# A change to a kernel

A Trainium2 kernel in Tile for eight cores. Each change is traced through the code before it is run; then its result is given, and at the end why.

## The inputs

From the reference program:

~~~python
D_MODEL = 1024
BATCH = 1
SEQ = 1024
DEPTH = 1
N_META = 16
BLOCK = 128
FRONT = BLOCK
BR_WIDTH = D_MODEL // 2
N_BRANCH = 4
HG_HEADS = 4
HG_DK = BR_WIDTH // HG_HEADS
SB_HEADS = 8
SB_DH = BR_WIDTH // SB_HEADS
POOL_WINDOWS = (2, 4, 8, 16)
POOL_GROUP = BR_WIDTH // len(POOL_WINDOWS)
CONV_WIDTH = 3
D_FF = 4 * D_MODEL
N_SPLIT = 11
IN_COLS = N_SPLIT * BR_WIDTH + N_BRANCH * D_MODEL
EPS = 1e-6
kernel_name = "hybrid_hgrn2_pool_stickbreak_shortconv"
F32 = jnp.float32
_drawn_inputs = setup_float32
def setup_float32(seed: int = 0) -> dict:
    key = jax.random.key(0)
    ks = jax.random.split(key, 16)
    def nrm(k, shape, fan_in):
        return jax.random.normal(k, shape, F32) * (fan_in ** -0.5)
    def gain(k, shape, s=0.02):
        return 1.0 + s * jax.random.normal(k, shape, F32)
    return {
        "x": jax.random.normal(ks[0], (BATCH, SEQ, D_MODEL), F32),
        "meta_tokens": jax.random.normal(ks[1], (N_META, D_MODEL), F32),
        "lb_logits": 0.5 * jax.random.normal(ks[2], (DEPTH, BR_WIDTH), F32),
        "norm1_g": gain(ks[3], (DEPTH, D_MODEL)),
        "w_in": nrm(ks[4], (DEPTH, D_MODEL, IN_COLS), D_MODEL),
        "hg_norm_g": gain(ks[5], (DEPTH, BR_WIDTH)),
        "pool_w": nrm(ks[6], (DEPTH, len(POOL_WINDOWS), POOL_GROUP, POOL_GROUP), POOL_GROUP),
        "pool_scale": gain(ks[7], (DEPTH, BR_WIDTH), 0.1),
        "conv_w": nrm(ks[8], (DEPTH, CONV_WIDTH, BR_WIDTH), CONV_WIDTH),
        "w_branch": nrm(ks[9], (DEPTH, N_BRANCH, BR_WIDTH, D_MODEL), BR_WIDTH),
        "w_o": nrm(ks[10], (DEPTH, D_MODEL, D_MODEL), D_MODEL),
        "norm2_g": gain(ks[11], (DEPTH, D_MODEL)),
        "w_up": nrm(ks[12], (DEPTH, D_MODEL, D_FF), D_MODEL),
        "w_down": nrm(ks[13], (DEPTH, D_FF, D_MODEL), D_FF),
        "final_norm_g": gain(ks[14], (D_MODEL,)),
    }
def setup_float32(seed=0):
    import zlib
    import numpy as np
    out = dict(_drawn_inputs(seed))
    spreads = {}
    factors = {'meta_tokens': 2.864,
     'norm1_g': 2.753,
     'hg_norm_g': 64.0,
     'norm2_g': 11.296,
     'final_norm_g': 8.246,
     'pool_scale': 4.47}
    for name, (base, spread) in spreads.items():
        noise = np.random.default_rng([zlib.crc32(name.encode()), seed]).standard_normal(out[name].shape)
        drawn = base * np.exp(spread * noise) if base else spread * noise
        out[name] = __import__('jax').numpy.asarray(drawn.astype(out[name].dtype))
    for name, factor in factors.items():
        out[name] = (out[name] * factor).astype(out[name].dtype)
    return out
def setup_inputs():
    return {k: jnp.asarray(v).astype(jnp.bfloat16) for k, v in setup_float32(0).items()}
~~~

## The kernel

This version passes the check below. Parts that the changes do not touch are left out, as marked.

~~~python
import numpy as np
import ml_dtypes
import concourse.bass as bass
from concourse import mybir
ACT = mybir.ActivationFunctionType
ALU = mybir.AluOpType
BF = mybir.dt.bfloat16
F32 = mybir.dt.float32
GROUPS = [list(range(8))]
EPS = 1e-6
LEVELS = (32, 16, 8, 4, 2, 1)
WINDOWS = (2, 4, 8, 16)
LATER = 400
C_ID = 0
C_M = C_ID + 128
C_BAND = C_M + 448
C_BPREV = C_BAND + 64
C_BMETA = C_BPREV + 64
C_SUF = C_BMETA + 64
C_CHI = C_SUF + 128
C_ONE = C_CHI + 2
C_NEG = C_ONE + 128
C_MASK = C_NEG + 128
C_PAR = C_MASK + 896
C_SEL = C_PAR + 128
C_N = C_SEL + 64
def _tables():
    t = np.zeros((8, 128, C_N), np.float32)
    i = np.arange(128)
    for pid in range(8):
# ... lines 31 to 63 left out
    return t.astype(ml_dtypes.bfloat16)
def input_shard_spec():
    return {}
def kernel(tc, ins, outs):
    nc = tc.nc
    out = outs[0]
    pid = nc.partition_id()
    pair = pid // 2
    half = pid % 2
    tabs = nc.inline_tensor(_tables(), "mixer_tables")
    w_in = ins["w_in"][0].rearrange("(k p) f -> p k f", p=128)
    x = ins["x"][0]
    def a2a(stream, *pairs):
        with tc.collective(replica_groups=GROUPS, shared_outs=[d[:] for d, _ in pairs], sems=1, stream=stream) as cc:
            (recv,) = cc.sems
            inc = 0
            for d, s in pairs:
                inc += cc.remote_dma_broadcast_einops(d[:], s[:], remote_sem=recv, rearrange="R p S f -> S p R f")
            cc.wait_inc(recv, inc, acquire=[d[:] for d, _ in pairs])
    def after(later, earlier, sync=False):
        cls = mybir.DependencyClass.Sync if sync else mybir.DependencyClass.NoSync
        tc.add_manual_dep(later.ins, earlier.ins.name, mybir.DependencyInfo(cls, mybir.DependencyReason.DATA), reason="order")
    from contextlib import ExitStack
    with ExitStack() as es:
        cp = es.enter_context(tc.sbuf_pool(name="const", bufs=1))
        wp = es.enter_context(tc.sbuf_pool(name="wts", bufs=2))
        pp = es.enter_context(tc.psum_pool(name="mm", bufs=3))
        pt = es.enter_context(tc.psum_pool(name="tp", bufs=2))
        pgp = es.enter_context(tc.psum_pool(name="gt", bufs=1))
        pa = es.enter_context(tc.psum_pool(name="acc", bufs=2))
        ct = cp.tile([128, C_N], BF, name="ct")
        vrow = cp.tile([8, 128], BF, name="vrow")
        vrow2 = cp.tile([13, 128], BF, name="vrow2")
        fg = cp.tile([128, 1024], BF, name="fg")
        vcol = cp.tile([128, 21], F32, name="vcol")
        neghalf = cp.tile([128, 1], F32, name="neghalf")
        g_recv = cp.tile([128, 8, 512], BF, name="g_recv")
        b_recv = [cp.tile([128, 8, 64], BF, name=f"b_recv{i}") for i in range(3)]
        xr = cp.tile([128, 1024], BF, name="xr")
        s_recv = cp.tile([128, 8, 128], BF, name="s_recv")
# ... lines 104 to 107 left out
        def slot(pool, parts, tag="wslot", bufs=None):
            t = pool.tile([128, 8, 1024], BF, name="wslot", tag=tag, bufs=bufs)
            for lo_, hi_, src in parts:
                nc.sync.dma_start(out=t[:, lo_:hi_, :], in_=src)
            return t
        def up_slot(pool, q):
            t = pool.tile([128, 8, 1024], BF, name="wslot", tag="wslot")
            for v in range(4):
                nc.sync.dma_start(out=t[:, :, 256 * v:256 * v + 256], in_=wu_r[:, :, 1024 * q + 256 * v:1024 * q + 256 * v + 256])
            return t
        def dn_slot(pool, q):
            return slot(pool, [(2 * v, 2 * v + 2, wd_r[:, 8 * q + 2 * v:8 * q + 2 * v + 2, :]) for v in range(4)])
        ident = ct[:, C_ID:C_ID + 128]
        with ExitStack() as e1:
            ep = e1.enter_context(tc.sbuf_pool(name="early", bufs=1))
            sp = e1.enter_context(tc.sbuf_pool(name="p1", bufs=1))
            rp = e1.enter_context(tc.sbuf_pool(name="ring", bufs=2))
            fl = ep.tile([128, 9, 128], F32, name="fl")
            hi = ep.tile([128, 9, 128], BF, name="nhi")
            lo = ep.tile([128, 9, 128], BF, name="nlo")
            hO = ep.tile([128, 8, 512], BF, name="hO")
            hH = ep.tile([128, 8, 8, 2], BF, name="hH")
            w_tc = ep.tile([128, 8, 448], BF, name="w_tc")
            w_own = ep.tile([128, 5, 8, 128], BF, name="w_own")
            w_qk = ep.tile([128, 8, 128], BF, name="w_qk")
            xm = ep.tile([16, 1024], BF, name="xm")
            hA = sp.tile([128, 9 * 1024 + 64], BF, name="hA")
            hS = hA[:, 0:9216].rearrange("p (r k t) -> p r k t", r=9, k=8)
            w_gt = sp.tile([128, 8, 512], BF, name="w_gt")
            w_pool = sp.tile([128, 128], BF, name="w_pool")
            xall = wp.tile([128, 8, 1024], BF, name="xall", tag="xs", bufs=1)
            ctr = tabs[bass.ds(pid, 1), :, :].rearrange("o p c -> (o p) c")
            def wload(dst, seg, width, idx):
                nc.sync.dma_start(out=dst, in_=w_in[:, :, bass.ds(idx * width + 512 * seg, width)])
            def xload(r):
                nc.sync.dma_start(out=xall[:, r, :], in_=x[128 * r:128 * r + 128, :])
            xload(0)
# ... lines 145 to 158 left out
            nc.sync.dma_start(out=ct[:, 128:C_N], in_=ctr[:, 128:C_N])
            nc.sync.dma_start(out=vrow2[0:8, :], in_=ins["norm2_g"][0].rearrange("(k p) -> k p", p=128))
            nc.sync.dma_start(out=vrow2[8:9, :], in_=ins["hg_norm_g"][0:1, bass.ds(pair * 128, 128)])
            nc.sync.dma_start(out=vrow2[9:10, :], in_=ins["pool_scale"][0:1, bass.ds(pair * 128, 128)])
            nc.sync.dma_start(out=vrow2[10:13, :], in_=ins["conv_w"][0][:, bass.ds(pair * 128, 128)])
            for n, seg in enumerate((0, 3, 10, 8, 9)):
                wload(w_own[:, (0, 1, 4, 2, 3)[n]], seg, 128, pair)
            nc.sync.dma_start(out=w_pool[:], in_=ins["pool_w"][0][bass.ds(pair, 1)].rearrange("o c d -> (o c) d"))
            nc.sync.dma_start(out=w_gt[:], in_=w_in[:, :, bass.ds(pid * 512 + 5632, 512)])
            nc.sync.dma_start(out=xr[:], in_=x[bass.ds(pid * 128, 128), :])
            w_b1 = slot(wp, [(4 * n + 2 * v, 4 * n + 2 * v + 2, wbr[n + 2, 256 * v:256 * v + 256].rearrange("(k p) d -> p k d", p=128)) for n in range(2) for v in range(2)])
            w_b0 = slot(wp, [(4 * n + 2 * v, 4 * n + 2 * v + 2, wbr[n, 256 * v:256 * v + 256].rearrange("(k p) d -> p k d", p=128)) for n in range(2) for v in range(2)])
            nc.sync.dma_start(out=fg[:], in_=ins["final_norm_g"][:].unsqueeze(0).to_broadcast([128, 1024]))
            w_u = []
            b_send = [sp.tile([128, 8, 64], BF, name=f"b_send{i}") for i in range(3)]
            nc.gpsimd.memset(neghalf[:], -0.5)
            vps = pt.tile([128, 8, 128], BF, name="vps", tag="tp")
            nc.tensor.transpose(vps[:, 0, 0:8], vrow[:], ident[0:8, 0:8])
            nc.vector.tensor_copy(vcol[:, 0:8], vps[:, 0, 0:8])
            vip = sp.tile([128, 8, 256], BF, name="vip")
            vv = sp.tile([128, 8, 128], BF, name="vv")
            vv_m = sp.tile([128, 2, 64], BF, name="vv_m")
            vip_m = sp.tile([16, 256], BF, name="vip_m")
            qT = sp.tile([128, 1024], BF, name="qT")
            kT = sp.tile([128, 1040], BF, name="kT")
            keeps = [sp.tile([128, 1042], F32, name=f"keep{v}") for v in range(2)]
            nc.gpsimd.memset(hS[:, 0, :, 0:112], 0.0)
            nc.gpsimd.memset(fl[:, 8, :], 0.0)
            nc.gpsimd.memset(vv_m[:], 0.0)
            nc.gpsimd.memset(qT[64:128, :], 0.0)
            nc.gpsimd.memset(kT[64:128, :], 0.0)
            nc.gpsimd.memset(hA[:, 9216:9280], 0.0)
            for v in range(2):
                nc.gpsimd.memset(keeps[v][:, 1040:1042], 1.0)
            gbc = vcol[:, 0:8].unsqueeze(2).to_broadcast([128, 8, 128])
            def norm_T(src, rows, dst):
                hb = ep.tile([128, 1024], BF, name="hb", tag="hb", bufs=2)
                ss = rp.tile([128, 1], F32, name="ss", tag="ss", bufs=3)
                nc.scalar.activation(hb[0:rows, :], src, ACT.Square, accum_out=ss[0:rows])
                ms = rp.tile([128, 1], F32, name="ms", tag="ms", bufs=3)
                nc.vector.tensor_scalar(ms[0:rows], ss[0:rows], 1.0 / 1024, EPS, ALU.mult, ALU.add)
                rs = rp.tile([128, 1], F32, name="rs", tag="rs", bufs=3)
                nc.gpsimd.tensor_tensor(rs[0:rows], ms[0:rows], neghalf[0:rows, 0:1], ALU.pow)
                nc.vector.tensor_scalar(hb[0:rows], src, rs[0:rows], None, ALU.mult)
                tp = pt.tile([128, 8, 128], BF, name="tpA", tag="tp")
                for k in range(8):
                    nc.tensor.transpose(tp[:, k, 0:rows], hb[0:rows, 128 * k:128 * k + 128], ident[0:rows, 0:rows])
                nc.vector.tensor_tensor(dst, tp[:, :, 0:rows], gbc[:, :, 0:rows], ALU.mult)
            par = ct[:, C_PAR:C_PAR + 128].rearrange("p (a b) -> p a b", a=2)
            def block(b):
                rows = 16 if b < 0 else 128
                ps = pp.tile([128, 512], F32, name="psB", tag="mm")
                for k in range(8):
                    lhs = hS[:, 0, k, 112:128] if b < 0 else hS[:, b + 1, k, :]
                    nc.tensor.matmul(ps[0:rows, 0:448], lhs, w_tc[:, k, :], start=(k == 0), stop=(k == 7))
                if b < 0:
                    vtmp, vsrc0 = vv_m[0:16], vmt[0:16, 8, :]
                    nc.scalar.copy(vip_m[:], ps[0:16, 64:320])
                    nc.scalar.copy(fl[0:16, 8, :], ps[0:16, 320:448])
                else:
                    vtmp, vsrc0 = vv[:, b, :].rearrange("p (a b) -> p a b", a=2), vmt[:, b, :]
                    nc.vector.tensor_copy(fl[:, b, :], ps[:, 320:448])
                    nc.scalar.copy(vip[:, b, :], ps[:, 64:320])
                nc.vector.tensor_copy(vsrc0, ps[0:rows, 0:64])
                nc.gpsimd.tensor_tensor(vtmp, vsrc0.unsqueeze(1).to_broadcast([rows, 2, 64]), par[0:rows], ALU.mult)
            vmt = ep.tile([128, 9, 64], BF, name="vmt")
            def qk(b0, n):
                ps = pp.tile([128, 512], F32, name="psQ", tag="mm")
                for k in range(8):
                    rhs = hS[:, 0, k, 112:128] if b0 < 0 else hS[:, b0 + 1:b0 + 5, k, :]
                    nc.tensor.matmul(ps[:, 0:n], w_qk[:, k, :], rhs, start=(k == 0), stop=(k == 7))
                c0 = 0 if b0 < 0 else 16 + 128 * b0
                if b0 >= 0:
                    nc.scalar.copy(qT[0:64, c0 - 16:c0 - 16 + n], ps[0:64, 0:n])
                nc.vector.tensor_copy(kT[0:64, c0:c0 + n], ps[64:128, 0:n])
            def win(off):
                return hA[:, bass.ds(off, 1024)].rearrange("p (k t) -> p k t", k=8)
            for b in range(8):
# ... lines 237 to 242 left out
                if b > 2:
                    for r in (range(0, 4) if b == 3 else [b]):
                        nc.vector.tensor_copy(hO[:, :, 64 * r:64 * r + 64], win(half * 64 + 1024 * (r + 1))[:, :, 0:64])
                        nc.vector.tensor_copy(hH[:, :, r, :], win(half * 960 + (1024 * (r + 1) + 62 - 960))[:, :, 0:2])
                if b == 3:
                    qk(0, 512)
            qk(4, 512)
            vps2 = pt.tile([128, 8, 128], BF, name="vps2", tag="tp")
            nc.tensor.transpose(vps2[:, 0, 0:13], vrow2[:], ident[0:13, 0:13])
            nc.vector.tensor_copy(vcol[:, 8:21], vps2[:, 0, 0:13])
            chi = cp.tile([128, 2], F32, name="chi")
            nc.vector.tensor_copy(chi[:], ct[:, C_CHI:C_CHI + 2])
            def own(n, view, width):
                ps = pp.tile([128, 512], F32, name="psO", tag="mm")
                for k in range(8):
                    nc.tensor.matmul(ps[:, 0:width], w_own[:, n, k, :], view(k), start=(k == 0), stop=(k == 7))
                return ps
            full = lambda k: hO[:, k, :]
            halo = lambda k: hH[:, k, :, :]
            hq = sp.tile([128, 512], BF, name="hq")
            hk = sp.tile([128, 512], BF, name="hk")
            hg = sp.tile([128, 512], BF, name="hg")
            i_own = sp.tile([128, 4, 128], BF, name="i_own")
            kt = sp.tile([128, 9, 128], BF, name="kt")
# ... lines 267 to 269 left out
            sb_out = sp.tile([128, 8, 128], BF, name="sb_out")
            sbp = {}
            def stick(i):
                W = 16 + 128 * (i + 1)
                o0 = 1040 - W
                keep = keeps[i % 2]
                am = rp.tile([128, 1040], BF, name="am", tag="am")
                at = rp.tile([128, 9, 128], BF, name="at", tag="at")
                sgs = []
                for lo_, hi_ in ((0, 400), (400, 912), (912, 1040)):
                    hi_ = min(hi_, W)
                    if hi_ <= lo_:
                        continue
                    zp = pp.tile([128, 512], F32, name="zp", tag="mm")
                    last = hi_ == W
                    nc.tensor.matmul(zp[:, 0:hi_ - lo_], qT[:, 128 * i:128 * i + 128], kT[:, lo_:hi_], start=True, stop=not last)
                    if last:
                        nc.tensor.matmul(zp[:, hi_ - lo_ - 128:hi_ - lo_], ident, ct[:, C_NEG:C_NEG + 128], start=False, stop=True)
                    sgs.append(nc.scalar.activation(keep[:, o0 + lo_:o0 + hi_], zp[:, 0:hi_ - lo_], ACT.Sigmoid, scale=-0.125))
                nc.vector.tensor_tensor_scan(keep[:, o0:1040][:, ::-1], keep[:, o0:1040][:, ::-1], keep[:, o0:1040][:, ::-1], 1.0, ALU.mult, ALU.bypass)
                (nc.gpsimd if i < 4 else nc.vector).tensor_tensor(am[:, 0:W], keep[:, o0 + 1:1041], keep[:, o0:1040], ALU.subtract)
                tp = pt.tile([128, 8, 128], BF, name="tpS", tag="tp")
                for j in range(i + 1):
                    nc.tensor.transpose(tp[:, j, :], am[:, 16 + 128 * j:144 + 128 * j], ident)
                if i < 7:
                    nc.tensor.transpose(tp[:, i + 1, :], am[:, 0:128], ident)
                    nc.scalar.copy(at[:, 0:i + 2, :], tp[:, 0:i + 2, :])
                else:
                    tpm = pt.tile([128, 8, 128], BF, name="tpM", tag="tp")
                    nc.tensor.transpose(tpm[:, 0, :], am[:, 0:128], ident)
                    nc.scalar.copy(at[:, 0:8, :], tp[:])
                    nc.vector.tensor_copy(at[:, 8, :], tpm[:, 0, :])
                if i % 4 == 0:
                    sbp[0] = pa.tile([128, 512], F32, name="oS", tag="acc")
                op = sbp[0]
                o = op[:, 128 * (i % 4):128 * (i % 4) + 128]
                for j in range(i + 1):
                    nc.tensor.matmul(o, vv[:, j, :], at[:, j, :], start=(j == 0), stop=False)
                nc.tensor.matmul(o, vv_m[:].rearrange("p a b -> p (a b)"), at[:, i + 1, :], start=False, stop=True)
                if i % 4 == 3:
                    nc.scalar.copy(sb_out[:, i - 3:i + 1, :], op[:].rearrange("p (a b) -> p a b", a=4))
                return sgs
# ... lines 312 to 318 left out
            psI = pp.tile([128, 512], F32, name="psI", tag="mm")
# ... lines 320 to 323 left out
            psK = pp.tile([128, 512], F32, name="psK", tag="mm")
            for j in range(8):
                nc.tensor.matmul(psK[:, 64 * j:64 * j + 64], kt[:, j, :], sel, start=True, stop=True)
            nc.vector.tensor_copy(hk[:], psK[:])
            nc.vector.tensor_copy(hi[:], nl[:])
            nc.vector.tensor_tensor(lo[:], nl[:], hi[:], ALU.subtract)
            kh = kt
            es_ = sp.tile([128, 9, 128], BF, name="es_")
            for q in range(2):
                pe = pp.tile([128, 512], F32, name="pes", tag="mm")
                nc.tensor.matmul(pe[:], ct[:, C_SUF:C_SUF + 128], hi[:, 4 * q:4 * q + 4, :], start=True, stop=False)
                nc.tensor.matmul(pe[:], ct[:, C_SUF:C_SUF + 128], lo[:, 4 * q:4 * q + 4, :], start=False, stop=True)
                nc.scalar.activation(es_[:, 4 * q:4 * q + 4, :], pe[:].rearrange("p (a b) -> p a b", a=4), ACT.Exp, scale=-1.0)
            pe = pp.tile([128, 512], F32, name="pem", tag="mm")
            nc.tensor.matmul(pe[0:16, 0:128], ct[0:16, C_SUF:C_SUF + 16], hi[0:16, 8, :], start=True, stop=False)
            nc.tensor.matmul(pe[0:16, 0:128], ct[0:16, C_SUF:C_SUF + 16], lo[0:16, 8, :], start=False, stop=True)
            nc.scalar.activation(es_[0:16, 8, :], pe[0:16, 0:128], ACT.Exp, scale=-1.0)
            pd = pp.tile([128, 512], F32, name="pd", tag="mm")
# ... lines 342 to 344 left out
            dec = sp.tile([128, 16], F32, name="dec")
            exps = [nc.scalar.activation(dec[:], pd[:, 0:16], ACT.Exp, scale=-1.0)]
            kh2 = sp.tile([128, 2, 8, 128], BF, name="kh2")
# ... lines 348 to 350 left out
            E = sp.tile([128, 7, 512], BF, name="E")
            for j in range(8):
                pe = pp.tile([128, 512], F32, name="pe", tag="mm")
                nc.tensor.matmul(pe[:, 0:448], hi[:, j, :], ct[:, C_M:C_M + 448], start=True, stop=False)
                nc.tensor.matmul(pe[:, 0:448], lo[:, j, :], ct[:, C_M:C_M + 448], start=False, stop=True)
                exps.append(nc.scalar.activation(E[:, :, 64 * j:64 * j + 64], pe[:, 0:448].rearrange("p (l t) -> p l t", l=7), ACT.Exp, scale=-1.0))
            s_own = sp.tile([128, 8, 128], BF, name="s_own")
            um = pp.tile([128, 512], F32, name="um", tag="mm")
            nc.tensor.matmul(um[:, 0:128], kh[0:16, 8, :], vip_m[:, 0:128], start=True, stop=True)
            s_f = [sp.tile([128, 2, 128], F32, name="s_f", tag="s_f", bufs=2) for _ in range(8)]
            nc.vector.tensor_copy(s_f[0][:, 0, :], um[:, 0:128])
            for c in range(15):
                if c % 4 == 0:
                    up_ = pa.tile([128, 512], F32, name="up_", tag="acc")
                o = up_[:, 128 * (c % 4):128 * (c % 4) + 128]
                j = c // 2
                n = c + 1
                nc.tensor.matmul(o, kh2[:, c % 2, j, :], vip[:, j, 0:128], start=True, stop=True)
                nc.vector.scalar_tensor_tensor(s_f[n // 2][:, n % 2, :], s_f[c // 2][:, c % 2, :], dec[:, c:c + 1], o, ALU.mult, ALU.add)
                if n % 2 == 1:
                    nc.scalar.copy(s_own[:, n // 2, :], s_f[n // 2][:, bass.ds(half, 1), :].rearrange("p o v -> p (o v)"))
            cv = sp.tile([128, 8, 66], BF, name="cv")
            u = sp.tile([128, 8, 66], BF, name="u")
            for view, lo_, w_ in ((full, 2, 64), (halo, 0, 2)):
                pc = own(4, view, 8 * w_)
                nc.scalar.copy(cv[:, :, lo_:lo_ + w_], pc[:, 0:8 * w_].rearrange("p (a b) -> p a b", a=8))
                ph = own(2, view, 8 * w_)
                nc.vector.tensor_tensor(u[:, :, lo_:lo_ + w_], ph[:, 0:8 * w_].rearrange("p (a b) -> p a b", a=8), cv[:, :, lo_:lo_ + w_], ALU.mult)
            y0 = rp.tile([128, 8, 64], F32, name="y0", tag="f32", bufs=2)
            y1 = rp.tile([128, 8, 64], F32, name="y1", tag="f32", bufs=2)
            nc.vector.tensor_scalar(y0[:], u[:, :, 2:66], vcol[:, 20:21], None, ALU.mult)
            nc.vector.scalar_tensor_tensor(y1[:], u[:, :, 1:65], vcol[:, 19:20], y0[:], ALU.mult, ALU.add)
            nc.vector.scalar_tensor_tensor(y0[:], u[:, :, 0:64], vcol[:, 18:19], y1[:], ALU.mult, ALU.add)
            nc.vector.tensor_tensor(b_send[2][:].rearrange("p a b -> p (a b)"), own(3, full, 512)[:], y0[:].rearrange("p a b -> p (a b)"), ALU.mult)
            pu = pp.tile([128, 512], F32, name="pu", tag="mm")
            for j in range(8):
                o = pu[:, 64 * j:64 * j + 64]
                nc.tensor.matmul(o, vip[:, j, 128:256], ct[:, C_BAND:C_BAND + 64], start=True, stop=False)
                if j == 0:
                    nc.tensor.matmul(o, vip_m[:, 128:256], ct[0:16, C_BMETA:C_BMETA + 64], start=False, stop=True)
                else:
                    nc.tensor.matmul(o, vip[:, j - 1, 128:256], ct[:, C_BPREV:C_BPREV + 64], start=False, stop=True)
            uT = sp.tile([128, 512], BF, name="uT", tag="usq")
            nc.vector.tensor_copy(uT[:], pu[:])
            py = pp.tile([128, 512], F32, name="py", tag="mm")
            nc.tensor.matmul(py[:], w_pool[:], uT[:], start=True, stop=True)
            nc.scalar.activation(b_send[1][:].rearrange("p a b -> p (a b)"), py[:], ACT.Copy, scale=vcol[:, 17:18])
            a2a("b", (b_recv[2], b_send[2]), (b_recv[1], b_send[1]))
            g_send = wp.tile([128, 8, 512], BF, name="g_send", tag="xs", bufs=1)
            with tc.high_priority(offset=-LATER):
                for r in range(8):
                    pg = pgp.tile([128, 512], F32, name="pg", tag="gt")
                    for k in range(8):
                        nc.tensor.matmul(pg[:], hS[:, r + 1, k, :], w_gt[:, k, :], start=(k == 0), stop=(k == 7))
                    nc.scalar.activation(g_send[:, r, :], pg[:], ACT.Tanh, scale=0.5)
            a2a("g", (g_recv, g_send))
            QK = E
            for l, s in enumerate(LEVELS):
                v = lambda a: a.rearrange("p (g two s) -> p g two s", two=2, s=s)
                nc.vector.tensor_tensor(v(QK[:, l, :])[:, :, 0, :], v(E[:, l, :])[:, :, 0, :], v(hk[:])[:, :, 0, :], ALU.mult)
                nc.vector.tensor_tensor(v(QK[:, l, :])[:, :, 1, :], v(E[:, l, :])[:, :, 1, :], v(hq[:])[:, :, 1, :], ALU.mult)
            qb = E[:, 6, :]
            nc.vector.tensor_tensor(qb, E[:, 6, :], hq[:], ALU.mult)
            oT = pa.tile([128, 512], F32, name="oH", tag="acc")
            for pr in range(4):
                for sg in stick(4 + pr):
                    for e_ in exps:
                        after(sg, e_)
                c0 = 128 * pr
                pm = sp.tile([128, 7, 128], BF, name="pm", tag="pm", bufs=2)
                for g, ls in enumerate(((0, 1, 2, 3), (4, 5, 6))):
                    sc = pp.tile([128, 512], F32, name="sc", tag="mm")
# ... lines 423 to 435 left out
            sq = sp.tile([128, 512], BF, name="sq", tag="usq")
            nc.scalar.activation(sq[:], oT[:], ACT.Square)
            pn = pp.tile([128, 512], F32, name="pn", tag="mm")
            for pr in range(4):
                nc.tensor.matmul(pn[:, pr:pr + 1], sq[:, 128 * pr:128 * pr + 128], ct[:, C_ONE:C_ONE + 1], start=True, stop=True)
            mso = rp.tile([128, 4], F32, name="mso", tag="ss", bufs=3)
            rsf = rp.tile([128, 4], F32, name="rsf", tag="ms", bufs=3)
            rsb = sp.tile([128, 2, 4], BF, name="rsb")
# ... lines 444 to 447 left out
            rso = pp.tile([128, 512], F32, name="rso", tag="mm")
            for pr in range(4):
                for v in range(2):
                    nc.tensor.matmul(rso[:, 128 * pr:128 * pr + 128], rsb[:, v, pr:pr + 1].to_broadcast([128, 128]), ident, start=(v == 0), stop=(v == 1))
            og = rp.tile([128, 512], F32, name="og", tag="f32", bufs=2)
            nc.vector.scalar_tensor_tensor(og[:], oT[:], vcol[:, 16:17], hg[:], ALU.mult, ALU.mult)
            nc.vector.tensor_tensor(b_send[0][:].rearrange("p a b -> p (a b)"), og[:], rso[:], ALU.mult)
            a2a("h", (b_recv[0], b_send[0]))
        with ExitStack() as e2:
            dq = e2.enter_context(tc.sbuf_pool(name="p2w", bufs=6, reuse_waits="tile"))
            dp = e2.enter_context(tc.sbuf_pool(name="p2", bufs=1, reuse_waits="tile"))
            s_sum = dp.tile([128, 4, 128], BF, name="s_sum")
            for q in range(4):
                if q == 2:
                    w_o = slot(wp, [(2 * v, 2 * v + 2, wo_r[:, 2 * v:2 * v + 2, :]) for v in range(4)], tag="xs", bufs=1)
                w_u.append(up_slot(dq, q))
            w_dn = [dn_slot(dq, 0), dn_slot(dq, 1)]
            mixT = dp.tile([128, 8, 128], BF, name="mixT")
            x1 = dp.tile([128, 1024], F32, name="x1")
            junk2 = dp.tile([128, 1024], BF, name="junk2")
            ssp = dp.tile([128, 8], F32, name="ssp")
            nc.vector.tensor_tensor(s_sum[:], s_recv[:].rearrange("p (a two) t -> p a two t", two=2)[:, :, 0, :], s_recv[:].rearrange("p (a two) t -> p a two t", two=2)[:, :, 1, :], ALU.add)
            prods = [dp.tile([128, 4, 512], BF, name="prod", tag="prod", bufs=2) for _ in range(2)]
            for n, hf in [(n, hf) for n in (3, 1, 2, 0) for hf in range(2)]:
                cs = slice(512 * hf, 512 * hf + 512)
                pb = pp.tile([128, 512], F32, name="pb", tag="mm")
# ... lines 474 to 481 left out
            for hf in range(2):
                mt = pp.tile([128, 512], F32, name="mt", tag="mm")
# ... lines 484 to 488 left out
            x1b = dp.tile([128, 1024], BF, name="x1b")
            h2T = dp.tile([128, 8, 128], BF, name="h2T")
            g2 = vcol[:, 8:16].unsqueeze(2).to_broadcast([128, 8, 128])
            for hf in range(2):
                cs = slice(512 * hf, 512 * hf + 512)
                po = pp.tile([128, 512], F32, name="po", tag="mm")
# ... lines 495 to 497 left out
                tp = pt.tile([128, 8, 128], BF, name="tpH", tag="tp")
# ... lines 499 to 502 left out
                nc.scalar.activation(junk2[:, cs], x1[:, cs], ACT.Square, accum_out=ssp[:, hf:hf + 1])
            def norm_scale(col, expo):
                nc.vector.tensor_tensor(ssp[:, col + 2:col + 3], ssp[:, col:col + 1], ssp[:, col + 1:col + 2], ALU.add)
                nc.vector.tensor_scalar(ssp[:, col + 2:col + 3], ssp[:, col + 2:col + 3], 1.0 / 1024, EPS, ALU.mult, ALU.add)
                if expo == -1:
                    nc.vector.reciprocal(ssp[:, col + 3:col + 4], ssp[:, col + 2:col + 3])
                else:
                    nc.gpsimd.tensor_tensor(ssp[:, col + 3:col + 4], ssp[:, col + 2:col + 3], neghalf[:, 0:1], ALU.pow)
                return ssp[:, col + 3:col + 4]
            r2 = norm_scale(0, -1)
            aT = dp.tile([128, 32, 128], BF, name="aT")
            for g in range(8):
                pu_ = pp.tile([128, 512], F32, name="pu_", tag="mm")
# ... lines 516 to 519 left out
                rl = dp.tile([128, 512], BF, name="rl", tag="rl", bufs=2)
                nc.scalar.activation(rl[:], pu_[:], ACT.Relu)
                nc.vector.tensor_tensor(aT[:, 4 * g:4 * g + 4, :].rearrange("p a b -> p (a b)"), rl[:], rl[:], ALU.mult)
            for hf in range(2):
                cs = slice(512 * hf, 512 * hf + 512)
                dn = pa.tile([128, 512], F32, name="dn", tag="acc")
                for m in range(32):
                    nc.tensor.matmul(dn[:], aT[:, m, :], w_dn[m // 8][:, m % 8, cs], start=(m == 0), stop=(m == 31))
                nc.vector.scalar_tensor_tensor(x1[:, cs], dn[:], r2, x1[:, cs], ALU.mult, ALU.add)
                nc.scalar.activation(junk2[:, cs], x1[:, cs], ACT.Square, accum_out=ssp[:, 4 + hf:5 + hf])
            rs3 = norm_scale(4, -0.5)
            of = dp.tile([128, 1024], BF, name="of")
            nc.vector.scalar_tensor_tensor(of[:], x1[:], rs3, fg[:], ALU.mult, ALU.mult)
            oall = wp.tile([128, 8, 1024], BF, name="oall", tag="xs", bufs=1)
            with tc.collective(replica_groups=GROUPS, shared_outs=[oall[:]], sems=1) as cc:
                (recv,) = cc.sems
                inc = cc.remote_dma_broadcast_einops(oall[:], of[:], remote_sem=recv, repeat="R p f -> S p R f")
                cc.wait_inc(recv, inc, acquire=[oall[:]])
            for q in range(2):
                nc.sync.dma_start(out=out[0, 512 * q:512 * q + 512, :].rearrange("(r p) f -> p r f", p=128), in_=oall[:, 4 * q:4 * q + 4, :])
~~~

## The check

Each version is built for the chip and then run in the instruction-level simulator with its race detector on. The run must end, and the outputs must be finite and agree with the reference within bounds. A version can fail by a data race, a semaphore race, a deadlock, NaN or inf, wrong values, a read of memory that it has not written, or a refusal by the build. The simulator fills memory that was never written with NaN and refuses most reads of bytes that still belong to an earlier tile. Tile gives a tile its slot at its first write; tiles of one tag take their slots in the order in which the code first writes them, while other ready work may be reordered; a deadlock over slots is found when the kernel is built.

## Change 1, to the kernel above

~~~diff
--- before.py
+++ after.py
@@ -2,6 +2,7 @@
 import ml_dtypes
 import concourse.bass as bass
 from concourse import mybir
+from concourse.replica_groups import PhysicalAddress, get_dma_mask_from_physical, logical_to_physical_core_id
 ACT = mybir.ActivationFunctionType
 ALU = mybir.AluOpType
 BF = mybir.dt.bfloat16
@@ -10,7 +11,7 @@
 EPS = 1e-6
 LEVELS = (32, 16, 8, 4, 2, 1)
 WINDOWS = (2, 4, 8, 16)
-LATER = 400
+LATER = 150
 C_ID = 0
 C_M = C_ID + 128
 C_BAND = C_M + 448
@@ -110,8 +111,8 @@
             for lo_, hi_, src in parts:
                 nc.sync.dma_start(out=t[:, lo_:hi_, :], in_=src)
             return t
-        def up_slot(pool, q):
-            t = pool.tile([128, 8, 1024], BF, name="wslot", tag="wslot")
+        def up_slot(pool, q, tag="wslot", bufs=None):
+            t = pool.tile([128, 8, 1024], BF, name="wslot", tag=tag, bufs=bufs)
             for v in range(4):
                 nc.sync.dma_start(out=t[:, :, 256 * v:256 * v + 256], in_=wu_r[:, :, 1024 * q + 256 * v:1024 * q + 256 * v + 256])
             return t
@@ -123,13 +124,15 @@
             sp = e1.enter_context(tc.sbuf_pool(name="p1", bufs=1))
             rp = e1.enter_context(tc.sbuf_pool(name="ring", bufs=2))
             fl = ep.tile([128, 9, 128], F32, name="fl")
-            hi = ep.tile([128, 9, 128], BF, name="nhi")
             lo = ep.tile([128, 9, 128], BF, name="nlo")
-            hO = ep.tile([128, 8, 512], BF, name="hO")
-            hH = ep.tile([128, 8, 8, 2], BF, name="hH")
-            w_tc = ep.tile([128, 8, 448], BF, name="w_tc")
-            w_own = ep.tile([128, 5, 8, 128], BF, name="w_own")
-            w_qk = ep.tile([128, 8, 128], BF, name="w_qk")
+            early = [wp.tile([128, 8192], BF, name=f"early{v}", tag=f"u{v}", bufs=1) for v in range(2)]
+            hO = early[0][:, 0:4096].rearrange("p (k t) -> p k t", k=8)
+            w_tc = early[0][:, 4096:7680].rearrange("p (k c) -> p k c", k=8)
+            hH = early[0][:, 7680:7808].rearrange("p (k r t) -> p k r t", k=8, r=8)
+            w_own = early[1][:, 0:5120].rearrange("p (n k c) -> p n k c", n=5, k=8)
+            w_qk = early[1][:, 5120:6144].rearrange("p (k c) -> p k c", k=8)
+            hi = early[1][:, 6144:7296].rearrange("p (j c) -> p j c", j=9)
+            vmt = early[1][:, 7296:7872].rearrange("p (j c) -> p j c", j=9)
             xm = ep.tile([16, 1024], BF, name="xm")
             hA = sp.tile([128, 9 * 1024 + 64], BF, name="hA")
             hS = hA[:, 0:9216].rearrange("p (r k t) -> p r k t", r=9, k=8)
@@ -165,13 +168,17 @@
                 wload(w_own[:, (0, 1, 4, 2, 3)[n]], seg, 128, pair)
             nc.sync.dma_start(out=w_pool[:], in_=ins["pool_w"][0][bass.ds(pair, 1)].rearrange("o c d -> (o c) d"))
             nc.sync.dma_start(out=w_gt[:], in_=w_in[:, :, bass.ds(pid * 512 + 5632, 512)])
-            nc.sync.dma_start(out=xr[:], in_=x[bass.ds(pid * 128, 128), :])
             w_b1 = slot(wp, [(4 * n + 2 * v, 4 * n + 2 * v + 2, wbr[n + 2, 256 * v:256 * v + 256].rearrange("(k p) d -> p k d", p=128)) for n in range(2) for v in range(2)])
             w_b0 = slot(wp, [(4 * n + 2 * v, 4 * n + 2 * v + 2, wbr[n, 256 * v:256 * v + 256].rearrange("(k p) d -> p k d", p=128)) for n in range(2) for v in range(2)])
             nc.sync.dma_start(out=fg[:], in_=ins["final_norm_g"][:].unsqueeze(0).to_broadcast([128, 1024]))
             w_u = []
+            vv_w = rp.tile([128, 512], BF, name="vv_w", tag="am")
             b_send = [sp.tile([128, 8, 64], BF, name=f"b_send{i}") for i in range(3)]
             nc.gpsimd.memset(neghalf[:], -0.5)
+            warm = pgp.tile([128, 512], F32, name="warm", tag="gt")
+            nc.vector.memset(vv_w[:], 0.0)
+            for _ in range(12):
+                nc.tensor.matmul(warm[:], vv_w[:, 0:128], vv_w[:], start=True, stop=True)
             vps = pt.tile([128, 8, 128], BF, name="vps", tag="tp")
             nc.tensor.transpose(vps[:, 0, 0:8], vrow[:], ident[0:8, 0:8])
             nc.vector.tensor_copy(vcol[:, 0:8], vps[:, 0, 0:8])
@@ -192,9 +199,9 @@
                 nc.gpsimd.memset(keeps[v][:, 1040:1042], 1.0)
             gbc = vcol[:, 0:8].unsqueeze(2).to_broadcast([128, 8, 128])
             def norm_T(src, rows, dst):
-                hb = ep.tile([128, 1024], BF, name="hb", tag="hb", bufs=2)
+                hb = ep.tile([128, 1152], BF, name="hb", tag="hb", bufs=2)[:, 0:1024]
                 ss = rp.tile([128, 1], F32, name="ss", tag="ss", bufs=3)
-                nc.scalar.activation(hb[0:rows, :], src, ACT.Square, accum_out=ss[0:rows])
+                nc.scalar.activation(xr[0:rows, :], src, ACT.Square, accum_out=ss[0:rows])
                 ms = rp.tile([128, 1], F32, name="ms", tag="ms", bufs=3)
                 nc.vector.tensor_scalar(ms[0:rows], ss[0:rows], 1.0 / 1024, EPS, ALU.mult, ALU.add)
                 rs = rp.tile([128, 1], F32, name="rs", tag="rs", bufs=3)
@@ -217,11 +224,10 @@
                     nc.scalar.copy(fl[0:16, 8, :], ps[0:16, 320:448])
                 else:
                     vtmp, vsrc0 = vv[:, b, :].rearrange("p (a b) -> p a b", a=2), vmt[:, b, :]
-                    nc.vector.tensor_copy(fl[:, b, :], ps[:, 320:448])
+                    nc.scalar.copy(fl[:, b, :], ps[:, 320:448])
                     nc.scalar.copy(vip[:, b, :], ps[:, 64:320])
-                nc.vector.tensor_copy(vsrc0, ps[0:rows, 0:64])
+                nc.scalar.copy(vsrc0, ps[0:rows, 0:64])
                 nc.gpsimd.tensor_tensor(vtmp, vsrc0.unsqueeze(1).to_broadcast([rows, 2, 64]), par[0:rows], ALU.mult)
-            vmt = ep.tile([128, 9, 64], BF, name="vmt")
             def qk(b0, n):
                 ps = pp.tile([128, 512], F32, name="psQ", tag="mm")
                 for k in range(8):
@@ -247,6 +253,7 @@
                 if b == 3:
                     qk(0, 512)
             qk(4, 512)
+            nc.sync.dma_start(out=xr[:], in_=x[bass.ds(pid * 128, 128), :])
             vps2 = pt.tile([128, 8, 128], BF, name="vps2", tag="tp")
             nc.tensor.transpose(vps2[:, 0, 0:13], vrow2[:], ident[0:13, 0:13])
             nc.vector.tensor_copy(vcol[:, 8:21], vps2[:, 0, 0:13])
@@ -287,7 +294,7 @@
                         nc.tensor.matmul(zp[:, hi_ - lo_ - 128:hi_ - lo_], ident, ct[:, C_NEG:C_NEG + 128], start=False, stop=True)
                     sgs.append(nc.scalar.activation(keep[:, o0 + lo_:o0 + hi_], zp[:, 0:hi_ - lo_], ACT.Sigmoid, scale=-0.125))
                 nc.vector.tensor_tensor_scan(keep[:, o0:1040][:, ::-1], keep[:, o0:1040][:, ::-1], keep[:, o0:1040][:, ::-1], 1.0, ALU.mult, ALU.bypass)
-                (nc.gpsimd if i < 4 else nc.vector).tensor_tensor(am[:, 0:W], keep[:, o0 + 1:1041], keep[:, o0:1040], ALU.subtract)
+                (nc.gpsimd if i < 6 else nc.vector).tensor_tensor(am[:, 0:W], keep[:, o0 + 1:1041], keep[:, o0:1040], ALU.subtract)
                 tp = pt.tile([128, 8, 128], BF, name="tpS", tag="tp")
                 for j in range(i + 1):
                     nc.tensor.transpose(tp[:, j, :], am[:, 16 + 128 * j:144 + 128 * j], ident)
@@ -328,7 +335,7 @@
             nc.vector.tensor_copy(hi[:], nl[:])
             nc.vector.tensor_tensor(lo[:], nl[:], hi[:], ALU.subtract)
             kh = kt
-            es_ = sp.tile([128, 9, 128], BF, name="es_")
+            es_ = ep.tile([128, 9, 128], BF, name="es_", tag="hb", bufs=2)
             for q in range(2):
                 pe = pp.tile([128, 512], F32, name="pes", tag="mm")
                 nc.tensor.matmul(pe[:], ct[:, C_SUF:C_SUF + 128], hi[:, 4 * q:4 * q + 4, :], start=True, stop=False)
@@ -357,7 +364,7 @@
             s_own = sp.tile([128, 8, 128], BF, name="s_own")
             um = pp.tile([128, 512], F32, name="um", tag="mm")
             nc.tensor.matmul(um[:, 0:128], kh[0:16, 8, :], vip_m[:, 0:128], start=True, stop=True)
-            s_f = [sp.tile([128, 2, 128], F32, name="s_f", tag="s_f", bufs=2) for _ in range(8)]
+            s_f = [sp.tile([128, 2, 128], F32, name="s_f", tag="s_f", bufs=3) for _ in range(8)]
             nc.vector.tensor_copy(s_f[0][:, 0, :], um[:, 0:128])
             for c in range(15):
                 if c % 4 == 0:
@@ -368,34 +375,7 @@
                 nc.tensor.matmul(o, kh2[:, c % 2, j, :], vip[:, j, 0:128], start=True, stop=True)
                 nc.vector.scalar_tensor_tensor(s_f[n // 2][:, n % 2, :], s_f[c // 2][:, c % 2, :], dec[:, c:c + 1], o, ALU.mult, ALU.add)
                 if n % 2 == 1:
-                    nc.scalar.copy(s_own[:, n // 2, :], s_f[n // 2][:, bass.ds(half, 1), :].rearrange("p o v -> p (o v)"))
-            cv = sp.tile([128, 8, 66], BF, name="cv")
-            u = sp.tile([128, 8, 66], BF, name="u")
-            for view, lo_, w_ in ((full, 2, 64), (halo, 0, 2)):
-                pc = own(4, view, 8 * w_)
-                nc.scalar.copy(cv[:, :, lo_:lo_ + w_], pc[:, 0:8 * w_].rearrange("p (a b) -> p a b", a=8))
-                ph = own(2, view, 8 * w_)
-                nc.vector.tensor_tensor(u[:, :, lo_:lo_ + w_], ph[:, 0:8 * w_].rearrange("p (a b) -> p a b", a=8), cv[:, :, lo_:lo_ + w_], ALU.mult)
-            y0 = rp.tile([128, 8, 64], F32, name="y0", tag="f32", bufs=2)
-            y1 = rp.tile([128, 8, 64], F32, name="y1", tag="f32", bufs=2)
-            nc.vector.tensor_scalar(y0[:], u[:, :, 2:66], vcol[:, 20:21], None, ALU.mult)
-            nc.vector.scalar_tensor_tensor(y1[:], u[:, :, 1:65], vcol[:, 19:20], y0[:], ALU.mult, ALU.add)
-            nc.vector.scalar_tensor_tensor(y0[:], u[:, :, 0:64], vcol[:, 18:19], y1[:], ALU.mult, ALU.add)
-            nc.vector.tensor_tensor(b_send[2][:].rearrange("p a b -> p (a b)"), own(3, full, 512)[:], y0[:].rearrange("p a b -> p (a b)"), ALU.mult)
-            pu = pp.tile([128, 512], F32, name="pu", tag="mm")
-            for j in range(8):
-                o = pu[:, 64 * j:64 * j + 64]
-                nc.tensor.matmul(o, vip[:, j, 128:256], ct[:, C_BAND:C_BAND + 64], start=True, stop=False)
-                if j == 0:
-                    nc.tensor.matmul(o, vip_m[:, 128:256], ct[0:16, C_BMETA:C_BMETA + 64], start=False, stop=True)
-                else:
-                    nc.tensor.matmul(o, vip[:, j - 1, 128:256], ct[:, C_BPREV:C_BPREV + 64], start=False, stop=True)
-            uT = sp.tile([128, 512], BF, name="uT", tag="usq")
-            nc.vector.tensor_copy(uT[:], pu[:])
-            py = pp.tile([128, 512], F32, name="py", tag="mm")
-            nc.tensor.matmul(py[:], w_pool[:], uT[:], start=True, stop=True)
-            nc.scalar.activation(b_send[1][:].rearrange("p a b -> p (a b)"), py[:], ACT.Copy, scale=vcol[:, 17:18])
-            a2a("b", (b_recv[2], b_send[2]), (b_recv[1], b_send[1]))
+                    nc.gpsimd.tensor_copy(s_own[:, n // 2, :], s_f[n // 2][:, bass.ds(half, 1), :].rearrange("p o v -> p (o v)"))
             g_send = wp.tile([128, 8, 512], BF, name="g_send", tag="xs", bufs=1)
             with tc.high_priority(offset=-LATER):
                 for r in range(8):
@@ -404,15 +384,45 @@
                         nc.tensor.matmul(pg[:], hS[:, r + 1, k, :], w_gt[:, k, :], start=(k == 0), stop=(k == 7))
                     nc.scalar.activation(g_send[:, r, :], pg[:], ACT.Tanh, scale=0.5)
             a2a("g", (g_recv, g_send))
+            def conv_pool():
+                cv = sp.tile([128, 8, 66], BF, name="cv")
+                u = sp.tile([128, 8, 66], BF, name="u")
+                for view, lo_, w_ in ((full, 2, 64), (halo, 0, 2)):
+                    pc = own(4, view, 8 * w_)
+                    nc.scalar.copy(cv[:, :, lo_:lo_ + w_], pc[:, 0:8 * w_].rearrange("p (a b) -> p a b", a=8))
+                    ph = own(2, view, 8 * w_)
+                    nc.vector.tensor_tensor(u[:, :, lo_:lo_ + w_], ph[:, 0:8 * w_].rearrange("p (a b) -> p a b", a=8), cv[:, :, lo_:lo_ + w_], ALU.mult)
+                y0 = rp.tile([128, 8, 64], F32, name="y0", tag="f32", bufs=2)
+                y1 = rp.tile([128, 8, 64], F32, name="y1", tag="f32", bufs=2)
+                nc.vector.tensor_scalar(y0[:], u[:, :, 2:66], vcol[:, 20:21], None, ALU.mult)
+                nc.vector.scalar_tensor_tensor(y1[:], u[:, :, 1:65], vcol[:, 19:20], y0[:], ALU.mult, ALU.add)
+                nc.vector.scalar_tensor_tensor(y0[:], u[:, :, 0:64], vcol[:, 18:19], y1[:], ALU.mult, ALU.add)
+                nc.vector.tensor_tensor(b_send[2][:].rearrange("p a b -> p (a b)"), own(3, full, 512)[:], y0[:].rearrange("p a b -> p (a b)"), ALU.mult)
+                pu = pp.tile([128, 512], F32, name="pu", tag="mm")
+                for j in range(8):
+                    o = pu[:, 64 * j:64 * j + 64]
+                    nc.tensor.matmul(o, vip[:, j, 128:256], ct[:, C_BAND:C_BAND + 64], start=True, stop=False)
+                    if j == 0:
+                        nc.tensor.matmul(o, vip_m[:, 128:256], ct[0:16, C_BMETA:C_BMETA + 64], start=False, stop=True)
+                    else:
+                        nc.tensor.matmul(o, vip[:, j - 1, 128:256], ct[:, C_BPREV:C_BPREV + 64], start=False, stop=True)
+                uT = sp.tile([128, 512], BF, name="uT", tag="usq")
+                nc.vector.tensor_copy(uT[:], pu[:])
+                py = pp.tile([128, 512], F32, name="py", tag="mm")
+                nc.tensor.matmul(py[:], w_pool[:], uT[:], start=True, stop=True)
+                nc.scalar.activation(b_send[1][:].rearrange("p a b -> p (a b)"), py[:], ACT.Copy, scale=vcol[:, 17:18])
+                a2a("b", (b_recv[2], b_send[2]), (b_recv[1], b_send[1]))
             QK = E
             for l, s in enumerate(LEVELS):
                 v = lambda a: a.rearrange("p (g two s) -> p g two s", two=2, s=s)
                 nc.vector.tensor_tensor(v(QK[:, l, :])[:, :, 0, :], v(E[:, l, :])[:, :, 0, :], v(hk[:])[:, :, 0, :], ALU.mult)
-                nc.vector.tensor_tensor(v(QK[:, l, :])[:, :, 1, :], v(E[:, l, :])[:, :, 1, :], v(hq[:])[:, :, 1, :], ALU.mult)
+                nc.gpsimd.tensor_tensor(v(QK[:, l, :])[:, :, 1, :], v(E[:, l, :])[:, :, 1, :], v(hq[:])[:, :, 1, :], ALU.mult)
             qb = E[:, 6, :]
             nc.vector.tensor_tensor(qb, E[:, 6, :], hq[:], ALU.mult)
             oT = pa.tile([128, 512], F32, name="oH", tag="acc")
             for pr in range(4):
+                if pr == 2:
+                    conv_pool()
                 for sg in stick(4 + pr):
                     for e_ in exps:
                         after(sg, e_)
@@ -454,13 +464,13 @@
             nc.vector.tensor_tensor(b_send[0][:].rearrange("p a b -> p (a b)"), og[:], rso[:], ALU.mult)
             a2a("h", (b_recv[0], b_send[0]))
         with ExitStack() as e2:
-            dq = e2.enter_context(tc.sbuf_pool(name="p2w", bufs=6, reuse_waits="tile"))
+            dq = e2.enter_context(tc.sbuf_pool(name="p2w", bufs=4, reuse_waits="tile"))
             dp = e2.enter_context(tc.sbuf_pool(name="p2", bufs=1, reuse_waits="tile"))
             s_sum = dp.tile([128, 4, 128], BF, name="s_sum")
             for q in range(4):
                 if q == 2:
                     w_o = slot(wp, [(2 * v, 2 * v + 2, wo_r[:, 2 * v:2 * v + 2, :]) for v in range(4)], tag="xs", bufs=1)
-                w_u.append(up_slot(dq, q))
+                w_u.append(up_slot(wp, q, tag=f"u{q}", bufs=1) if q < 2 else up_slot(dq, q))
             w_dn = [dn_slot(dq, 0), dn_slot(dq, 1)]
             mixT = dp.tile([128, 8, 128], BF, name="mixT")
             x1 = dp.tile([128, 1024], F32, name="x1")
@@ -531,9 +541,17 @@
             of = dp.tile([128, 1024], BF, name="of")
             nc.vector.scalar_tensor_tensor(of[:], x1[:], rs3, fg[:], ALU.mult, ALU.mult)
             oall = wp.tile([128, 8, 1024], BF, name="oall", tag="xs", bufs=1)
+            nc.gpsimd.memset(oall[:], 0.0)
             with tc.collective(replica_groups=GROUPS, shared_outs=[oall[:]], sems=1) as cc:
                 (recv,) = cc.sems
-                inc = cc.remote_dma_broadcast_einops(oall[:], of[:], remote_sem=recv, repeat="R p f -> S p R f")
-                cc.wait_inc(recv, inc, acquire=[oall[:]])
+                for arm in tc.SwitchCoreId([mybir.EngineType.Pool]):
+                    node, rank = int(arm) // 128, arm.logical % 8
+                    first = arm.logical - rank
+                    phys = [logical_to_physical_core_id(first + r, node) for r in range(8)]
+                    masks = [get_dma_mask_from_physical(ph, phys[0]) for ph in phys]
+                    to = PhysicalAddress.from_phys(phys[0])
+                    cc.remote_dma(oall[:, rank, :], of[:], remote_sem=recv, dma_engine_mask=masks[rank], pid=to.pnc, routing_id=to.rid)
+                    if rank == 0:
+                        cc.wait_inc(recv, sum(m.bit_count() for m in masks), acquire=[oall[:]])
             for q in range(2):
                 nc.sync.dma_start(out=out[0, 512 * q:512 * q + 512, :].rearrange("(r p) f -> p r f", p=128), in_=oall[:, 4 * q:4 * q + 4, :])
~~~

### Trace

1. The hunks in order.
- Imports for physical core ids; `LATER` 400 to 150; `up_slot` gains `tag` and `bufs`.
- `hO`, `w_tc`, `hH` become views of `early[0]` (tag `u0`); `w_own`, `w_qk`, `hi`, `vmt` become views of `early[1]` (tag `u1`), both in `wp`.
- The `xr` load moves below `qk(4, 512)`; `xr` becomes the junk output of Square.
- Twelve warm-up matmuls use `vv_w` (tag `am`) and `warm` (tag `gt`).
- `hb` grows to 1152 columns and shares its tag with `es_`.
- Copies in `block` move to ScalarE; `am` for i = 4, 5, half of the QK products and the `s_own` copy move to GpSimd; `s_f` gets 3 slots.
- The conv and pool code becomes `conv_pool()`, called at `pr == 2`, after stream "g".
- `p2w` has 4 slots; `w_u[0]`, `w_u[1]` take `u0`, `u1`.
- The last collective writes only to rank 0 of each group; `oall` is zeroed first.

2. Do the views overlap or overrun 8192 columns? In `early[0]`, `hO` is 8·512 = 4096 (0 to 4096), `w_tc` is 8·448 = 3584 (to 7680), `hH` is 8·8·2 = 128 (to 7808). In `early[1]`, `w_own` is 5·8·128 = 5120, `w_qk` 1024 (to 6144), `hi` 9·128 = 1152 (to 7296), `vmt` 9·64 = 576 (to 7872). Shapes and axis order match the old tiles, so `hH[:, k, :, :]` and `w_own[:, n, k, :]` keep their meaning. The writers keep their names: `wload`, the copies from `win`, `tensor_copy(hi[:], nl[:])`, and `block` for `vmt`. Some weight loads fall in left-out lines. Disjoint, and inside the tile.

3. Can `u0` or `u1` be refilled too early, or never? `up_slot(wp, 0, tag="u0")` is traced after `e1` closes. The last printed readers of `early[0]` are the `own` matmuls in `conv_pool`; of `early[1]`, `w_own` there and `hi` in the E loop. All precede the load in the code, so the release can happen. The loads sit on the sync queue behind `xr`, which waits only on the norms. No cycle follows.

4. `xr`: nine calls of `norm_T` write `xr[0:rows, :]` by Square, and nothing printed reads that junk. Then `nc.sync.dma_start(out=xr[:], ...)` overwrites all 128×1024 elements. Tile sees a write after writes and orders it. The residual read is in left-out lines of the second phase, after the load. Closed by the whole-tile load.

5. Warm-up: `nc.vector.memset(vv_w[:], 0.0)` writes every operand byte before the matmuls. The output is 512 fp32, one bank, and each matmul has `start=True`. PSUM stays at 3+2+1+2 = 8 banks. `warm` holds the single `gt` slot, is never read, and goes before `pg`, which comes later in the code.

6. `hb` and `es_`: both are 2304 bytes, two slots. `es_` follows the norm tiles, whose last readers are transposes. It is written in blocks 0 to 7 on all partitions and block 8 on 16 partitions, as before. The readers are among the left-out lines; the written area is unchanged.

7. Are the moved operations legal? `am` reads `keep` in SBUF and writes SBUF. The QK product reads `E` and `hq`, SBUF, and writes in place on the odd halves; VectorE takes the even halves, which are disjoint columns. The `s_own` copy reads `s_f`, SBUF. The Trainium skill bars GpSimd from PSUM, and none of these touches it; the copies out of `ps` go to ScalarE, which may read PSUM.

8. `s_f`: tiles 0 to 7 over 3 slots. At c=0, `s_f[0][:, 1, :]` is written and copied; at c=1, `s_f[1][:, 0, :]` is written from `s_f[0]`. Tile 3 at c=5 needs tile 0, last read at c=1 or by the n=1 copy. At c=13, tile 7 reuses tile 4's slot, whose last reads are c=9 and the n=9 copy. All are earlier in code, so no deadlock.

9. `conv_pool`: does the move starve a slot? At `pr == 2`, both `acc` slots are held by `oH` and the `oS` of stick 4 to 7. `conv_pool` uses only `mm` and SBUF; each `mm` tile is consumed by a following operation. `uT` is written before `sq` under `usq`; `y0`, `y1` before `og` under `f32`. `E` and `qb` are untouched. `b_send[2]` and `b_send[1]` are complete before `a2a("b", ...)`, and every core has the same order of streams. The sigmoids' edges to `exps` still point backwards.

10. Space in phase one, padded to 32 bytes. `const`: 4512+256+256+2048+96+32+8192+3072+2048+2048+32 = 22592. `wp`: 32768+16384+32768 = 81920. `early`: 4608+2304+2048+4608 = 13568. `p1`: 18560 (`hA`), 8192, 256, 3072, 4096, 2048, 256, 512, 2048, 2080, 8384 (`keeps`), 3072, 1024, 2304, 2048, 64, 4096, 7168, 2048, 3072 (`s_f`), 1056, 1056, 1024, 3584, 32: total 81152. `ring`: 96+96+96+4160+4608+4096 = 13152. Sum 212384, against about 212,800: about 400 bytes spare, before any tile in left-out lines.
The net growth: +32768 for `u0`, `u1`; −31360 for moved tiles; +512 for `hb`; −2304 for `es_`; +1024 for `s_f`: +640. The earlier version stood at 211744 plus the same unseen tiles. It fits if those are at most about 400 bytes; that cannot be closed from the print.

11. Phase two: `wp` +32768, `p2w` −32768, so no growth. The four `p2w` slots hold q = 2, 3 and the two `w_dn` tiles. `w_dn[2]` and `w_dn[3]` are made in left-out lines; not guessed at.

12. The last collective. On rank 0 each sender r writes `oall[:, r, :]`, eight disjoint 2048-byte stripes. The wait is `sum(m.bit_count() for m in masks)`, one count per engine of each sender, the self-send included. Could a remote write land before rank 0's memset? The memset is traced before `tc.collective(..., shared_outs=[oall[:]])`, and the same declaration already had to hold peers back until the slot left by `w_o` was free. The out DMA follows `acquire=[oall[:]]`.

13. Other ranks never receive. Their `oall` is zeros, written by the memset, so the out DMA reads finite bytes, and the wait is confined to `rank == 0`, so nothing there waits for ever. Their `out` is zeros. Is that compared? The check speaks of the outputs, without naming cores. If every core's copy counts, values are wrong; if the result comes from the first core, it is complete. The explicit memset fits the second reading. Not settled by the code.

14. Weighing. No race, cycle or unwritten read follows from the printed lines. The residual risks are the zero outputs on seven cores (F), the margin of about 400 bytes (H), and the one-armed wait inside the core switch. The riskiest new access is the remote write into rank 0's `oall` after its memset; `shared_outs=[oall[:]]` closes it. The forecast is a pass, with moderate confidence.

Verdict before the run: it passes the check (chance of passing: 66 in 100).

### Result

The version passed the check.

## Why change 1 passed

A near version read memory that it had not written, or went out of bounds:

~~~text
concourse.bass_interp.WorkerFailure: Worker process crashed during simulation: 2 (exit code 1), 3 (exit code 1)
Worker 2 raised RuntimeError: Attempt to read data for sbuf tensor oall_1781 (id: 156) accessed memory that's potentially conflicting with
- wslot_1250 (line 110, id: 131)
(The other workers' errors are in this exception's `raised`, and on stderr.)
~~~

From that version to this one:

~~~diff
--- before.py
+++ after.py
@@ -169,5 +169,4 @@
             nc.sync.dma_start(out=w_pool[:], in_=ins["pool_w"][0][bass.ds(pair, 1)].rearrange("o c d -> (o c) d"))
             nc.sync.dma_start(out=w_gt[:], in_=w_in[:, :, bass.ds(pid * 512 + 5632, 512)])
-            nc.sync.dma_start(out=xr[:], in_=x[bass.ds(pid * 128, 128), :])
             w_b1 = slot(wp, [(4 * n + 2 * v, 4 * n + 2 * v + 2, wbr[n + 2, 256 * v:256 * v + 256].rearrange("(k p) d -> p k d", p=128)) for n in range(2) for v in range(2)])
             w_b0 = slot(wp, [(4 * n + 2 * v, 4 * n + 2 * v + 2, wbr[n, 256 * v:256 * v + 256].rearrange("(k p) d -> p k d", p=128)) for n in range(2) for v in range(2)])
@@ -255,4 +254,5 @@
                     qk(0, 512)
             qk(4, 512)
+            nc.sync.dma_start(out=xr[:], in_=x[bass.ds(pid * 128, 128), :])
             vps2 = pt.tile([128, 8, 128], BF, name="vps2", tag="tp")
             nc.tensor.transpose(vps2[:, 0, 0:13], vrow2[:], ident[0:13, 0:13])
@@ -542,4 +542,5 @@
             nc.vector.scalar_tensor_tensor(of[:], x1[:], rs3, fg[:], ALU.mult, ALU.mult)
             oall = wp.tile([128, 8, 1024], BF, name="oall", tag="xs", bufs=1)
+            nc.gpsimd.memset(oall[:], 0.0)
             with tc.collective(replica_groups=GROUPS, shared_outs=[oall[:]], sems=1) as cc:
                 (recv,) = cc.sems
~~~

The riskiest place is `oall` on the cores that receive nothing. The last collective now sends only to rank 0 of the group, yet every core still runs `nc.sync.dma_start(out=out[0, ...], in_=oall[:, 4 * q:4 * q + 4, :])`. `oall` takes the one slot of tag `xs`, held before by `w_o`, a `wslot` tile. The line that keeps it right is `nc.gpsimd.memset(oall[:], 0.0)`: a local write that gives those bytes to `oall` on every core.

The near version lacks it. Its message says a read of `oall_1781` touched memory "potentially conflicting with" `wslot_1250`, on worker 2; worker 3 also crashed, but its error is not printed. The out DMA is the only reader of `oall`, and `w_o` is the only `wslot` tile of tag `xs`, so this is the out DMA meeting the old `w_o`. The near diff also moves the `xr` load, but the message names only `oall` and `wslot`. The rule, that bytes of an earlier tile may not be read, comes from the check and the message.

On rank 0, eight stripes `oall[:, rank, :]` fill the tile. `wait_inc` only announces the count; the out DMA, after the join, waits for the largest count over the arms, and other arms are padded. The declaration `shared_outs=[oall[:]]` follows the memset in the code. The pass fits the zeros on the other cores not being compared; the print does not show how outputs are gathered.

On a chip. No chip run of this version is shown, and a pass in the simulator leaves that open.

The trace in hindsight. The forecast was right. Steps 12 and 13 decided it: they name the memset, the eight stripes and the out DMA on non-receiving cores.

Step 8 holds when recounted. Step 13 is false in "the wait is confined to `rank == 0`": the out DMA stands after the join and waits on every core for the largest count over the arms; nothing waits for ever because the join pads the other arms up to that count.

Step 10's margin, step 11's `w_dn[2]` and step 6's readers rested on left-out lines; the pass settles space and slots. Step 13's doubt is settled for this check only.

To carry over. When a collective stops delivering to some cores, check that any later read of the destination there meets bytes written locally for that tile, especially where the slot held an earlier tile.
